# A change to a kernel

A Trainium2 kernel in raw Bass. Each change is traced through the code before it is run; then its result is given, and at the end why.

## The inputs

From the reference program:

~~~python
D_MODEL = 1024
BATCH = 1
SEQ = 256
DEPTH = 1
HEAD_DIM = 64
MIX_WIDTH = D_MODEL
FOX_WIDTH = MIX_WIDTH // 2
SB_WIDTH = MIX_WIDTH - FOX_WIDTH
N_FOX_HEADS = FOX_WIDTH // HEAD_DIM
N_SB_HEADS = SB_WIDTH // HEAD_DIM
IN_PROJ_WIDTH = 3 * FOX_WIDTH + 3 * SB_WIDTH + N_FOX_HEADS
Q_BLOCK = 128
N_MEM = 256
N_XATTN_HEADS = 4
XATTN_HEAD_DIM = D_MODEL // N_XATTN_HEADS
N_GROUPS = 4
EXPERTS_PER_GROUP = 4
N_EXPERTS = N_GROUPS * EXPERTS_PER_GROUP
TOP_K_IN_GROUP = 2
D_FF_EXPERT = D_MODEL // 4
EPS = 1e-6
DEPTH_2 = 2
GRID_W = 64
CTX_LEN = 256
F_GROUPS = 4
F_GROUP_DIM = D_MODEL // 16
F_WIDTH = F_GROUPS * F_GROUP_DIM
M_HEADS = 4
M_HEAD_DIM = 3 * D_MODEL // 32
M_WIDTH = M_HEADS * M_HEAD_DIM
M_CHUNK = 64
K_CONV = 5
A_HEADS = 4
A_NOPE = 64
A_ROPE = 32
A_V = 3 * D_MODEL // 32
A_WIDTH = A_HEADS * A_V
Q_LORA = D_MODEL // 4
KV_LORA = D_MODEL // 8
ROPE_THETA = 10000.0
MLP_HIDDEN = 4 * D_MODEL
MIX_WIDTH_2 = F_WIDTH + M_WIDTH + A_WIDTH
_drawn_inputs = setup_inputs
def setup_inputs(seed=0):
    out = dict(first_inputs(seed))
    for name, value in second_inputs(seed + 1).items():
        if name != "x":
            out[name + "_2"] = value
    return out
def setup_inputs(seed=0):
    import zlib
    import numpy as np
    out = dict(_drawn_inputs(seed))
    spreads = {}
    factors = {'norm_fox_out': 2.827,
     'norm_sb_out': 2.868,
     'norm_xattn': 8.0,
     'norm_mem': 8.0,
     'norm_ffn': 3.016,
     'b_router_group': 64.0,
     'b_router_expert': 6.702,
     'norm_final': 2.692,
     'g_norm1_2': 8.0,
     'g_norm2_2': 4.611,
     'g_mlstm_2': 27.814,
     'g_q_norm_2': 8.0,
     'g_kv_norm_2': 8.0}
    for name, (base, spread) in spreads.items():
        noise = np.random.default_rng([zlib.crc32(name.encode()), seed]).standard_normal(out[name].shape)
        drawn = base * np.exp(spread * noise) if base else spread * noise
        out[name] = __import__('jax').numpy.asarray(drawn.astype(out[name].dtype))
    for name, factor in factors.items():
        out[name] = (out[name] * factor).astype(out[name].dtype)
    return out
~~~

## The kernel

This version passes the check below. Parts that the changes do not touch are left out, as marked.

~~~python
from contextlib import ExitStack
import numpy as np
import concourse.bass as bass
from concourse import mybir
F32 = mybir.dt.float32
F32R = mybir.dt.float32r
ALU = mybir.AluOpType
ACT = mybir.ActivationFunctionType
AX_X = mybir.AxisListType.X
P = 128
D = 1024
KT = D // P
T = 256
TB = T // P
NF = 8
HD = 64
NX = 4
NE = 16
NL = 2
MH = 4
MD = 96
# ... lines 22 to 24 left out
EPS = 1e-6
# ... lines 26 to 29 left out
CTX, LAT, ALL = slice(0, T), slice(T, 2 * T), slice(0, 2 * T)
# ... lines 31 to 45 left out
MC = MT // 2
# ... lines 47 to 51 left out
for _l in range(NL):
# ... lines 53 to 56 left out
for _name, _n in _COLS:
    COL[_name] = (_at, _n)
    _at += _n
N_COLS = _at
# ... lines 61 to 69 stand in the diff
NORM, SQ_AT, ADD_AT, STEPS, HALVES = {}, {}, {}, {}, {}
_sq = _add = 0
for _i, (_name, _steps, _halves) in enumerate(NORM_LIST):
    NORM[_name], STEPS[_name], HALVES[_name] = _i, _steps, _halves
    SQ_AT[_name], ADD_AT[_name] = _sq, _add
    _sq += _steps
# ... lines 76 to 81 stand in the diff
for _name, _n in U_STEPS:
    U_AT[_name] = _at
    _at += _n
_HEAD_STEPS = (6, 7, 8, 9)
V_AT, V_N = {}, {}
_at = 0
for _name, _n in U_STEPS:
# ... lines 89 to 98 stand in the diff
    if name in V_N:
        return "u_v", V_AT[name] + V_N[name]
    if name == "fin1":
        return "fin1_tile", KT
    return "norm_out", OUT_NORMS.index(name) + 1
N_UNIT = 2 * NE
UNIT_TURN = 4
N_TURN = 3 * UNIT_TURN
MOE_TURNS = N_UNIT // UNIT_TURN - 1
def moe_pieces():
    order = [("gate", 0), ("up", 0)]
    for n in range(N_UNIT):
        if n + 1 < N_UNIT:
            order += [("gate", n + 1), ("up", n + 1)]
        order.append(("down", n))
# ... lines 114 to 122 stand in the diff
UNITS = [("fox", h, None) for h in range(NF)] + [("xat", h, None) for h in range(NX)]
for _l in range(NL):
    if _l == 0:
        UNITS += [(f"mctx{_l}", h, None) for h in range(MH)]
    UNITS += [(f"mlat{_l}", h, q) for h in range(MH) for q in range(TB)]
# ... lines 128 to 130 left out
class Jobs:
    def __init__(self):
        self.first, self.engines, self.counted = {}, [], []
    def add(self, phase, count, engine, counted=True):
# ... lines 135 to 151 left out
for _l in range(NL):
# ... lines 153 to 160 left out
def build(nc, w_stream, mod_stream, c_rows, ml_dram, table_in, small_in, x_in, mem_in, ctx_in, out):
    with ExitStack() as stack:
        sems = {}
        def S(name):
            if name not in sems:
                sems[name] = stack.enter_context(nc.semaphore(name))
            return sems[name]
        base = (nc.sbuf_base + 31) // 32 * 32
        top = [0]
        def at(name, shape, off, dtype=F32):
# ... lines 171 to 178 left out
        res = at("res", [P, KT, 2 * T], take(KT * 2 * T))
        uh_at = take(KT * 2 * T)
        uh = at("uh", [P, KT, 2 * T], uh_at, F32R)
        ul_at = take(KT * 2 * T)
        ul = at("ul", [P, KT, 2 * T], ul_at, F32R)
        uv = at("uv", [P, KT, 2 * T], ul_at)
        sq_at = take(5 * 512)
        sq = at("sq", [P, 5, 512], sq_at)
# ... lines 187 to 193 left out
        rstd = at("rstd", [P, 2 * T], take(2 * T))
        small = at("small", [P, 256], take(256))
        modv = at("modv", [P, 192], take(192))
        gmod = at("gmod", [P, 2 * NL, 16], take(64))
        macc = at("macc", [P, 2 * UNIT_TURN], take(16))
# ... lines 199 to 212 left out
        spent = at("spent", [P, 4, T], w0 + 12288)
# ... lines 214 to 237 left out
        hl = at("hl", [P, MC, 512], w0 + 8192, F32R)
        rt = small[:, 96:224].rearrange("p (b c) -> p b c", b=TB)
        emax = small[:, 96:128].rearrange("p (d q h) -> p d q h", d=2, q=4)
# ... lines 241 to 246 stand in the diff
        rows = [rows_buf[32 * d:32 * d + MH] for d in range(2)]
        pair = [stack.enter_context(nc.psum_tensor(f"pair{i}", [P, 1024], F32)) for i in range(4)]
        bank = [pair[i // 2][:, 512 * (i % 2):512 * (i % 2) + 512] for i in range(8)]
# ... lines 250 to 254 left out
        def tab(name, rows=P):
            a, n = COL[name]
            return table[0:rows, a:a + n]
# ... lines 258 to 263 left out
        def norm_bank(name):
            return bank[3 if name == "fox" else 7]
        class Chain:
            def __init__(self, eng, name):
                self.eng, self.sem, self.n, self.more = eng, S(name), 0, None
            def link(self, ins):
                ins.then_inc(self.sem, 1)
                self.n += 1
                self.eng.wait_ge(self.sem, self.n if self.more is None else self.more + self.n)
# ... lines 273 to 277 left out
        def full(eng, phase, j=0):
            n = JOBS.number(phase, j)
            eng.wait_ge(S("job_full"), JOBS.full(n))
# ... lines 281 to 298 left out
        def ml_tiles(l, kb, d):
            if kb >= 2:
                return {(2, 0): [2, 3], (2, 1): [2], (3, 0): [3], (3, 1): [2, 3]}[kb, d]
            ctx = {(0, 0): [0, 1], (0, 1): [0], (1, 0): [1], (1, 1): [0, 1]}[kb, d]
# ... lines 303 to 315 left out
        def _(sp):
# ... lines 317 to 336 left out
        def _(pool):
# ... lines 338 to 357 left out
            pool.wait_ge(S("job_full"), JOBS.full(JOBS.number("xkv", 7)))
            mod_loads(0)
            def row_load(l, h, k):
# ... lines 361 to 363 left out
                pool.dma_start(rb(l, h, k, cols), ml_dram[l, :, h, cols].rearrange("(o d) t -> o d t", o=1)
                               .to_broadcast([P, 2, cols.stop - cols.start])).then_inc(S(f"rb_in{h}_{k}"), 16)
            for l in range(NL):
# ... lines 367 to 374 left out
                pool.wait_ge(S("job_full"), JOBS.full(JOBS.number(f"va_{l}", 3)))
# ... lines 376 to 387 left out
                for j in range(2):
                    pool.wait_ge(S("u_l"), U_AT[f"y_{l}"] + MH + j + 1)
# ... lines 390 to 393 left out
                if l + 1 < NL:
                    pool.wait_ge(S("job_full"), JOBS.full(JOBS.number(f"out_{l}", 0)))
                    mod_loads(l + 1)
                    pool.wait_ge(S("mod_used"), (l + 2) * N_MOD)
                    pool.dma_start(lw[:, :], small_in[l + 1]).then_inc(S(f"lw_in{l + 1}"), 16)
        @block.scalar
        def _(act):
# ... lines 401 to 416 left out
            def square(name, t, src, p, n, after=True):
                if t == 0 and name not in LOOPED:
                    dst = sq[0:p, 3, 0:n]
                else:
                    dst = sq[0:p, t % 2, 0:n]
                    if t >= 3:
                        act.wait_ge(S("norm_add"), ADD_AT[name] + t - 2)
# ... lines 424 to 438 stand in the diff
                for hi, v, bias in parts:
                    if bias is None:
                        last = act.activation(hi, v, ACT.Copy)
                    else:
                        last = act.activation(hi, v, ACT.Identity, bias=bias)
                last.then_inc(S("u_h"), 1)
# ... lines 445 to 465 left out
            def log1p_rows(src, dst, sem_in, count, sem_out):
# ... lines 467 to 469 left out
                act.activation(dst, dst, ACT.Ln, bias=1.0).then_inc(S(sem_out), 1)
# ... lines 471 to 477 left out
            round_tiles("mix", LAT)
            act.activation(c_work[:, 0, :], tab("c16", 16), ACT.Exp, scale=-1.0).then_inc(S("c_exp"), 1)
            for s in range(8):
                split(S_QK + 2 * s + 1 + AHEAD)
                b = full(act, "qk", s)
                scale = HD ** -0.5 if s in (0, 1, 4, 5) else 1.0
                emptied(act.activation(qk[:, 2 * s:2 * s + 2, :], b[:, :].rearrange("p (a t) -> p a t", a=2), ACT.Copy,
                                       scale=scale), "act")
# ... lines 486 to 491 left out
                    round_tiles("mem", CTX)
# ... lines 493 to 499 left out
            for i in range(NF + 1):
                if i < NF:
# ... lines 502 to 504 left out
                    dst = kx[:, 2 * i:2 * i + 2, :] if i < 4 else vx[:, :, (i - 4) * T:(i - 3) * T]
# ... lines 506 to 508 left out
            for h in range(NF + 1):
                if h < NF:
# ... lines 511 to 516 left out
                    act.activation(t[:, 0, :], t[:, 0, :], ACT.Ln, bias=1.0).then_inc(S("sb_ln"), 1)
                if h >= 1:
                    g = h - 1
                    act.wait_ge(S("sb_arg"), g + 1)
                    act.activation(sbt[g % 2][:, 3, :], sbt[g % 2][:, 2, :], ACT.Exp).then_inc(S("sb_w"), 1)
# ... lines 522 to 530 left out
            round_tiles("fox", LAT, 4)
            round_tiles("sb", LAT, 4)
# ... lines 533 to 540 left out
            round_tiles("xattn", LAT)
            for s in range(4):
                split(S_XQ + 2 * s + 1 + AHEAD)
                b = full(act, "xq", s)
                emptied(act.activation(qx[:, 2 * s:2 * s + 2, :], b[:, :].rearrange("p (a t) -> p a t", a=2), ACT.Copy,
                                       scale=256 ** -0.5), "act")
            for i in range(NX + 2):
# ... lines 548 to 551 left out
                if i >= 2:
                    j = 2 * (i - 2)
                    round_u("xo", i - 2, [(uh[:, j:j + 2, LAT], uv[:, j:j + 2, LAT], None)],
                            ("sm_out", UNIT0["xat"] + i - 1))
# ... lines 556 to 561 stand in the diff
            act.wait_ge(S("rt_max"), 1)
            for b in range(TB):
                act.activation(rt[:, b, 24:28], rt[:, b, 0:4], ACT.Exp, bias=rt[:, b, 20:21],
# ... lines 565 to 570 stand in the diff
                               ACT.Copy).then_inc(S("gate_in"), 1)
            split(S_MOE + 2)
            def moe_unit(i, k):
                a, p = k + 1, 2 + 3 * k
                if k >= 0:
                    split_turn(i, N_TURN, S_MOE, p + 3, p + 3)
                act.wait_ge(S("moe_gate"), i * UNIT_TURN + (a + 1))
                act.activation(eg[:, a % 2, :], bank[4 + a % 2][:, 0:T], ACT.Silu).then_inc(S("moe_silu"), 1)
                split_turn(i, N_TURN, S_MOE, p + 4, p + 4)
                act.wait_ge(S("moe_v"), i * UNIT_TURN + (a + 1))
                act.activation(hidh[:, a % 2, :], eg[:, a % 2, :], ACT.Copy).then_inc(S("moe_hi"), 1)
                split_turn(i, N_TURN, S_MOE, p + 5, p + 5)
            moe_unit(0, -1)
            with act.Fori(0, MOE_TURNS) as i:
                for k in range(UNIT_TURN):
                    moe_unit(i, k)
            for k in range(UNIT_TURN - 1):
                moe_unit(MOE_TURNS, k)
# ... lines 589 to 605 stand in the diff
                    round_u(name, k, parts)
            for l in range(NL):
# ... lines 608 to 622 stand in the diff
                    if j == 7:
                        act.activation(kr[64:64 + RD, :], b[MD:MD + RD, :], ACT.Copy)
                    if j < 4 and l:
# ... lines 626 to 639 left out
                for j in range(8):
                    cc = cols if j < 4 else ALL
                    act.wait_ge(S("conv_sum"), 8 * l + j + 1)
                    act.activation(qc[:, j, cc], qc[:, j, cc], ACT.Silu).then_inc(S("conv_done"), 1)
# ... lines 644 to 651 left out
                wait_emptied(act, f"ckv_{l}", 0)
# ... lines 653 to 719 left out
                def exps(h, kb):
                    t = 4 * (l * MH + h) + kb
                    for d in range(2):
# ... lines 723 to 729 left out
                        act.activation(sq[:, 2 * (kb % 2) + d, c], rb(l, h, kb % 2, c)[:, d, :], ACT.Exp,
                                       bias=gcol[:, d, kb, h:h + 1]).then_inc(S("ml_e"), 1)
# ... lines 732 to 805 left out
        def _(pe):
            begun = []
# ... lines 808 to 813 left out
            def claim(phase, j=0):
                n = JOBS.number(phase, j)
                if n >= 4:
                    sem, count = JOBS.emptied(n - 4)
                    pe.wait_ge(S(sem), count)
                return bank[n % 4]
            def parts(n):
                pe.wait_ge(S("w_lo"), n + 1)
                if n:
                    begun.append(n)
# ... lines 824 to 826 left out
            def prod(o, n, j, xh, xl, start, stop, m=P, nr=P, **flags):
                h, lo = (w[0:nr, n % RING, j * P:j * P + m] for w in (wh, wl))
                mm(o, h, xh, start=start, stop=False, **flags)
                mm(o, h, xl, start=False, stop=False, **flags)
                return mm(o, lo, xh, start=False, stop=stop, **flags)
# ... lines 832 to 838 left out
            def turn_over(count, b):
                for _ in range(count):
                    pe.matmul(bank[b], spin[:, 0:P], spin[:, :], start=True, stop=True)
            def norm(name, p, n):
                before, after, spare = SPIN.get(name, (0, 0, 0))
                turn_over(before, spare)
                if STEPS[name] > 1:
                    end = ADD_AT[name] + STEPS[name] - (0 if name in LOOPED else 1)
                    pe.wait_ge(S("norm_add"), end)
                else:
                    pe.wait_ge(S("norm_sq"), SQ_AT[name] + 1)
                for j in range(HALVES[name]):
                    last = mm(norm_bank(name)[0:p, 0:n], ones[0:p, 0:p], sq[0:p, 3, j * n:(j + 1) * n],
                              start=(j == 0), stop=(j == HALVES[name] - 1))
                last.then_inc(S("norm_ms"), 1)
                turn_over(after, spare)
            def together(ready, n, outs):
                parts(n)
                pe.wait_ge(S("w_lo"), n + 3)
                for k in range(KT):
                    pe.wait_ge(S("u_l"), U_AT[ready] + k + 1)
                    for j, (o, m, cc, begins, signal) in enumerate(outs):
                        if k == KT - 1 and j:
                            begun.append(n + j)
                        last = prod(o, n + j, k, uh[:, k, cc], ul[:, k, cc], k == 0 and begins, k == KT - 1, m=m,
                                    skip_group_check=True)
                        if k == KT - 1 and signal:
                            last.then_inc(S(signal), 1)
# ... lines 867 to 883 left out
            def token_major(phase, j, n, c0):
                b = claim(phase, j)
                for p in range(2):
                    parts(n + p)
                    for tb in range(TB):
                        for k in range(4):
                            t = slice(c0 + tb * P, c0 + (tb + 1) * P)
                            last = prod_t(b[:, tb * T:(tb + 1) * T], n + p, k * T, T, uh[:, 4 * p + k, t],
                                          ul[:, 4 * p + k, t], p + tb + k == 0, p == 1 and k == 3,
                                          skip_group_check=True)
# ... lines 894 to 1028 left out
            pe.wait_ge(S("norm_rstd"), NORM["fox"] + 1)
# ... lines 1030 to 1042 left out
            for s in range(4):
                linear("xo", s, S_XO + 2 * s, LAT, ready="xo" if s == 0 else None)
            norm("ffn", P, T)
            few_rows(S_RT, bank[6], LAT, "ffn").then_inc(S("rt_logits"), 1)
            pe.wait_ge(S("rt_rows"), 1)
            for b in range(TB):
# ... lines 1049 to 1055 stand in the diff
                    pe.wait_ge(S("gate_in"), e - 1)
                for j in range(2):
                    for b in range(TB):
                        w = 96 + 64 * b + 44 + 2 * e + j
# ... lines 1060 to 1063 left out
            for j in range(4):
                b = claim("moe_y", j)
                for k in range(2):
                    mm(b[:, k * T:(k + 1) * T], hidl[:, 0, 0:P], uh[:, k, LAT], start=(k == 0), stop=False,
                       skip_group_check=True)
# ... lines 1069 to 1077 left out
            def down(i, a, p, final=False):
                pe.wait_ge(S("moe_lo"), i * UNIT_TURN + (a + 2))
                parts_turn(i, N_TURN, p)
                for o in range(KT):
                    last = prod(bank[(y0 + o // 2) % 4][:, (o % 2) * T:(o % 2 + 1) * T], p, o, hidh[:, a % 2, :],
# ... lines 1083 to 1088 stand in the diff
                    gate_up(i, k + 1, S_MOE + 2 + 3 * k)
                    down(i, k, S_MOE + 4 + 3 * k)
            for k in range(UNIT_TURN - 1):
# ... lines 1092 to 1103 stand in the diff
                    parts(p)
# ... lines 1105 to 1114 stand in the diff
                for s in range(4):
                    parts(p0 + 8 + s)
                    for tb in range(4):
                        for k in range(2):
                            t = slice(tb * P, (tb + 1) * P)
                            last = prod_t(banks[tb][:, 0:384], p0 + 8 + s, k * 384, 384, uh[:, 2 * s + k, t],
# ... lines 1121 to 1139 left out
                pe.wait_ge(S("norm_rstd"), NORM[f"cq_{l}"] + 1)
                norm(norm_ckv, P, 512)
                pe.wait_ge(S("norm_out"), normed(f"cq_{l}")[1])
# ... lines 1143 to 1156 left out
                pe.wait_ge(S("norm_out"), normed(f"ckv_{l}")[1])
# ... lines 1158 to 1166 left out
                for s in range(n // T):
# ... lines 1168 to 1175 left out
                    for ft in range(2):
                        b = claim(f"fy{s}_{l}", ft)
                        wait_emptied(pe, f"fa{s}_{l}", ft)
# ... lines 1179 to 1201 left out
                def values(h, kb):
                    kk = 4 * (l * MH + h) + kb
                    pe.wait_ge(S("ml_p"), kk + 1)
                    for d in range(2):
                        b = bank[mlb(l, 2 * (h % 2) + d)]
                        for q in ml_tiles(l, kb, d):
                            opens = kb == 0 and q == ml_tiles(l, 0, d)[0]
                            last = mm(b[:, q * (MD + 1):(q + 1) * (MD + 1)], sq[:, 2 * (kb % 2) + d, q * P:(q + 1) * P],
                                      mv[:, kb, h, :], start=opens, stop=(kb == 3),
                                      skip_group_check=True)
# ... lines 1212 to 1257 left out
                for half, name in enumerate("ab"):
# ... lines 1259 to 1281 left out
                    ready = 2 + MC * (2 * l + half)
# ... lines 1283 to 1297 left out
        def _(dve):
            ch = Chain(dve, "dve_step")
            tt, ts, stt = dve.tensor_tensor, dve.tensor_scalar, dve.scalar_tensor_tensor
# ... lines 1301 to 1311 left out
            def add_square(name, t, p, n):
                first = 0 if name in LOOPED else 1
                dve.wait_ge(S("norm_sq"), SQ_AT[name] + t + 1)
                if t > first:
                    dve.wait_ge(S("norm_add"), ADD_AT[name] + t - first)
                tt(sq[0:p, 3, 0:n], sq[0:p, 3, 0:n], sq[0:p, t % 2, 0:n], ALU.add).then_inc(S("norm_add"), 1)
            def add_squares(name, n):
                for t in range(1, STEPS[name]):
                    add_square(name, t, P, n)
            def rest(name, i, parts):
                dve.wait_ge(S("u_h"), U_AT[name] + i + 1)
                for lo, v, hi, shift in parts:
                    if shift is None:
                        last = tt(lo, v, hi.bitcast(F32), ALU.subtract)
                    else:
                        last = stt(lo, v, shift, hi.bitcast(F32), ALU.add, ALU.subtract)
                last.then_inc(S("u_l"), 1)
            def norm(name, steps):
                dve.wait_ge(S("norm_rstd"), NORM[name] + 1)
                done = []
                for i, (parts, lows) in enumerate(steps):
                    for o, src, g, r in parts:
                        last = stt(o, src, g, r, ALU.mult, ALU.mult)
                    last.then_inc(S("u_v"), 1)
                    done.append(lows)
                    if i >= 2:
                        rest(name, i - 2, done[i - 2])
                for i in range(max(0, len(done) - 2), len(done)):
                    rest(name, i, done[i])
                return last
# ... lines 1342 to 1382 left out
            norm_tiles("mix", res, "g_mix", LAT, LAT)
# ... lines 1384 to 1395 left out
            def mod_tiles(n, spent_to):
                for _ in range(n):
                    g = mod_at[0]
                    k = g % 2
                    dve.wait_ge(S(f"mod_in{k}"), 16 * (g // 2 + 1))
                    if g:
                        dve.wait_ge(S("mod_used"), g)
                    dot(0, k, 1, modv[:, 2 * g + 1:2 * g + 2], spent_to)
                    mod_last(0, k, 0, modv[:, 2 * g:2 * g + 1]).then_inc(S("mod_used"), 1)
                    mod_at[0] += 1
# ... lines 1406 to 1410 left out
                    norm_tiles("mem", res, "g_mem", CTX, CTX)
            split(S_V + AHEAD)
            dve.wait_ge(S("fox_f_full"), 1)
            ts(crow[:, 0, :], bank[6][0:NF, 0:T], tab("b_forget", NF), None, ALU.add).then_inc(S("fox_f"), 1)
# ... lines 1415 to 1421 left out
            tt(crow_r[:, 1, :], crow[:, 4, :], crow_r[:, 0, :].bitcast(F32), ALU.subtract).then_inc(S("fox_c"), 1)
            dve.tensor_copy(ident_r[:, :], ident).then_inc(S("fox_c"), 1)
            dve.tensor_copy(spin[:, :], tab("m_le")).then_inc(S("fox_c"), 1)
# ... lines 1425 to 1432 left out
            for h in range(NF + 2):
                if h < NF:
                    t = sbt[h % 2]
                    dve.wait_ge(S("sb_ln"), h + 1)
                    stt(t[:, 1, :], bank[4 + h % 2][:, :], 0.0, t[:, 0, :], ALU.max,
                        ALU.add).then_inc(S("sb_softplus"), 1)
                    dve.wait_ge(S("sb_softplus"), h + 1)
                    logs = t[:, 1, :].rearrange("p (k t) -> p k t", k=2)
                    stt(logs, m_ge[:, :, 0:T], 0.0, logs, ALU.is_ge, ALU.mult).then_inc(S("sb_log"), 1)
                if 1 <= h <= NF:
                    g = h - 1
                    dve.wait_ge(S("sb_t"), g + 1)
                    tt(sbt[g % 2][:, 2, :].rearrange("p (k t) -> p k t", k=2),
                       bank[6][:, :].rearrange("p (k t) -> p k t", k=2), m_ge[:, :, 0:T],
                       ALU.add).then_inc(S("sb_arg"), 1)
# ... lines 1448 to 1456 left out
                if h == 6:
                    dve.wait_ge(S("norm_rstd"), NORM["fox"] + 1)
                    g = tab("g_fox")
                    for j in range(4):
                        stt(uv[:, j, LAT], heads[:, j, :], g[:, j:j + 1], rstd[:, 0:T], ALU.mult,
                            ALU.mult).then_inc(S("u_v"), 1)
# ... lines 1463 to 1466 left out
            norm("sb", [([(uv[:, 4 + j, LAT], heads[:, 4 + j, :], g[:, j:j + 1], rstd[:, 0:T])],
                         [(ul[:, 4 + j, LAT], uv[:, 4 + j, LAT], uh[:, 4 + j, LAT], None)]) for j in range(4)])
            def add_to_res(phase, name, first, mods):
                for s in range(4):
                    split(first + 2 * s + 1 + AHEAD - (s == 3))
# ... lines 1472 to 1483 stand in the diff
                split(S_XQ + 2 * s + 1 + AHEAD)
                if s < MOD_XQ:
                    mod_tiles(1, spent[:, :, :])
            a = UNIT0["xat"]
            for i in range(NX + 3):
# ... lines 1489 to 1494 stand in the diff
                    j = 2 * (i - 3)
                    rest("xo", i - 3, [(ul[:, j:j + 2, LAT], uv[:, j:j + 2, LAT], uh[:, j:j + 2, LAT], None)])
# ... lines 1497 to 1502 stand in the diff
                return col.to_broadcast([P, TB, n])
            tmp, tmp2, oh2, picked = spare(80, 4), spare(48, 4), spare(224, 4), spare(16, 16)
            w4 = tab("w4").rearrange("p (b c) -> p b c", b=TB)
# ... lines 1506 to 1517 left out
            ts(nbest, best, -1.0, None, ALU.mult).then_inc(S("rt_max"), 1)
# ... lines 1519 to 1529 left out
            tt(diff, m2, m1, ALU.subtract).then_inc(S("rt_diff"), 1)
# ... lines 1531 to 1534 left out
            ch.link(tt(wb, wa, e2, ALU.mult))
            tt(tmp2, oh2, over(wb), ALU.mult)
            ch.link(tt(tmp, oh1, over(wa), ALU.mult))
            ch.link(tt(tmp, tmp, tmp2, ALU.add))
# ... lines 1539 to 1550 stand in the diff
                dve.wait_ge(S("moe_silu"), i * UNIT_TURN + (a + 1))
                tt(e_a, e_a, gates[:, bass.ds(i * 2 + a // 2, 1), :].rearrange("p a t -> p (a t)"),
                   ALU.mult).then_inc(S("moe_eg"), 1)
                split_turn(i, N_TURN, S_MOE, p + 4, p + 4)
# ... lines 1555 to 1566 stand in the diff
                if which:
                    dve.wait_ge(S(f"mod_in{g % 2}"), i * (8 * UNIT_TURN) + 16 * (g // 2 + 1))
                    dve.wait_ge(S("mod_used"), i * UNIT_TURN + g)
                    if k == 0:
                        dve.wait_ge(S("macc_out"), i + 1)
                    dot(0, g % 2, 1, macc[:, 2 * k + 1:2 * k + 2], spent[:, :, :])
                else:
                    mod_last(0, g % 2, 0, macc[:, 2 * k:2 * k + 1]).then_inc(S("mod_used"), 1)
            def mod_keep(i):
                dve.wait_ge(S("mod_used"), i * UNIT_TURN + (MOD_MOE + UNIT_TURN))
                dve.tensor_copy(modv[:, bass.ds(i * (2 * UNIT_TURN) + 2 * MOD_MOE, 2 * UNIT_TURN)],
                                macc[:, :]).then_inc(S("macc_out"), 1)
            moe_unit(0, -1)
            with dve.Fori(0, MOE_TURNS) as i:
# ... lines 1581 to 1617 stand in the diff
                off = 0 if (k2 == 0 or l == 0) else T
                steps = []
# ... lines 1620 to 1629 stand in the diff
                norm(f"n{k2 + 1}_{l}", steps)
            for l in range(NL):
# ... lines 1632 to 1642 stand in the diff
                    ri, rf = slice(32 * d, 32 * d + MH), slice(64 + 32 * d, 64 + 32 * d + MH)
                    ts(rows[d][:, 0, :], bank[4][ri, :], bg[ri, :], None, ALU.add)
                    ts(rows[d][:, 1, :], bank[4][rf, :], bg[rf, :], None, ALU.add).then_inc(S("ml_f"), 1)
# ... lines 1646 to 1650 left out
                def gate_rows(d):
# ... lines 1652 to 1668 left out
                    ts(rr[:, 3, :], rr[:, 3, :], -1.0, None, ALU.mult).then_inc(S("ml_rows"), 1)
                taps = tab(f"conv_{l}", MD).rearrange("p (h t) -> p h t", h=8)
                def conv(j):
                    wait_emptied(dve, f"mqk_{l}", j)
                    segs = slice(0, 2) if (l == 0 or j >= 4) else slice(1, 2)
                    cc = cols if j < 4 else ALL
# ... lines 1675 to 1681 left out
                for j in range(16):
                    split(p0 + j + AHEAD)
                    if j in (2, 3):
# ... lines 1685 to 1690 stand in the diff
                split(p0 + 20 + AHEAD)
                g = tab(f"g_qn_{l}")
                dve.wait_ge(S("norm_rstd"), NORM[f"cq_{l}"] + 1)
# ... lines 1694 to 1696 left out
                dve.wait_ge(S("norm_rstd"), NORM[f"ckv_{l}"] + 1)
                stt(ckv[:, :], ckv[:, :], tab(f"g_kvn_{l}"), rstd[:, :], ALU.mult, ALU.mult).then_inc(S("norm_out"), 1)
# ... lines 1699 to 1725 left out
                def args(h, kb):
# ... lines 1727 to 1729 left out
                    dve.wait_ge(S(f"rb_in{h}_{kb % 2}"), 16 * (l + 1))
                    for d in range(2):
# ... lines 1732 to 1736 left out
                        tt(a, a, masks[d][:, kb % 2, w], ALU.add).then_inc(S("ml_arg"), 1)
# ... lines 1738 to 1903 left out
def pack(inputs):
    f = {k: np.asarray(v) for k, v in inputs.items()}
    def fm(w, c0, c1, width=P, at=0):
# ... lines 1907 to 1952 left out
        for half in range(2):
# ... lines 1954 to 1984 left out
        for half in range(2):
# ... lines 1986 to 2007 left out
    mods = np.stack([f["w_mod_2"][l][:, t * P:(t + 1) * P].T for l, t in MOD_ORDER])
    small = np.zeros((NL, P, N_LCOLS), np.float32)
# ... lines 2010 to 2012 left out
        for k2 in (1, 2):
# ... lines 2014 to 2043 left out
~~~

## The check

Each version is built for the chip and then run in the instruction-level simulator with its race detector on. The run must end, and the outputs must be finite and agree with the reference within bounds. A version can fail by a data race, a semaphore race, a deadlock, NaN or inf, wrong values, a read of memory that it has not written, or a refusal by the build. The simulator fills memory that was never written with NaN and refuses most reads of bytes that still belong to an earlier tile.

## Change 1, to the kernel above

~~~diff
--- before.py
+++ after.py
@@ -61,9 +61,12 @@
 N_EARLY = COL[_COLS[EARLY][0]][0]
 LCOL = {"uq": (0, 768), "ukv": (768, 640)}
 N_LCOLS = 1408
-NORM_LIST = [("mix", 4, 2), ("mem", 4, 2), ("fox", 2, 2), ("sb", 2, 2), ("xattn", 4, 2), ("ffn", 4, 2), ("fin1", 4, 2)]
+NORM_LIST = [("mix", 4, 2), ("mem", 4, 2), ("fox", 2, 2), ("sb", 2, 2), ("xattn", 4, 2), ("ffn", 4, 2), ("ctx", 4, 2),
+             ("n1_0", 4, 2), ("fin1", 4, 2)]
 for _l in range(NL):
-    NORM_LIST += [(f"n1_{_l}", 8, 1), (f"cq_{_l}", 2, 1) if _l == 0 else (f"cq_{_l}", 1, 2), (f"ckv_{_l}", 1, 1)]
+    if _l:
+        NORM_LIST += [(f"n1_{_l}", 8, 1)]
+    NORM_LIST += [(f"cq_{_l}", 2, 1) if _l == 0 else (f"cq_{_l}", 1, 2), (f"ckv_{_l}", 1, 1)]
     NORM_LIST += [(f"n2_{_l}", 8, 1)]
 NORM_LIST += [("fin2", 8, 1)]
 LOOPED = ("n1_1", "fin2")
@@ -76,6 +79,8 @@
     _add += _steps if _name in LOOPED else _steps - 1
 U_STEPS = [("mix", 8), ("mem", 8), ("fox", 4), ("sb", 4), ("xattn", 8), ("xo", 4), ("ffn", 8)]
 for _l in range(NL):
+    if _l == 0:
+        U_STEPS += [("c1_0", 8)]
     U_STEPS += [(f"n1_{_l}", 8), (f"y_{_l}", 10), (f"n2_{_l}", 8)]
 U_AT = {}
 _at = 0
@@ -89,10 +94,10 @@
     V_AT[_name] = _at
     V_N[_name] = 0 if _name == "xo" else len(_HEAD_STEPS) if _name.startswith("y_") else _n
     _at += V_N[_name]
-SPIN = {"mix": (0, 19, 6), "sb": (5, 5, 6), "xattn": (6, 8, 6), "ffn": (6, 8, 6), "fin1": (24, 0, 4),
-        "n1_0": (34, 17, 5), "n2_0": (7, 17, 5), "n1_1": (18, 17, 6), "n2_1": (5, 8, 5)}
+SPIN = {"mix": (0, 19, 6), "sb": (5, 5, 6), "xattn": (6, 8, 6), "ffn": (6, 8, 6),
+        "n2_0": (7, 17, 5), "n1_1": (18, 17, 6), "n2_1": (5, 8, 5)}
 TAIL_SPIN = (6, 8)
-OUT_NORMS = [_name for _name, _, _ in NORM_LIST if _name not in V_N and _name != "fin1"]
+OUT_NORMS = [_name for _name, _, _ in NORM_LIST if _name not in V_N and _name not in ("fin1", "ctx")]
 def value_count(name, step):
     return V_AT[name] + (_HEAD_STEPS.index(step) if name.startswith("y_") else step) + 1
 def normed(name):
@@ -114,9 +119,9 @@
     return order
 N_MOD = 48
 MOD_SB = range(1, 7)
-MOD_OUT, MOD_XQ, MOD_XO = 4, 4, 2
-MOD_MOE = len(MOD_SB) + MOD_OUT + MOD_XQ + MOD_XO
-assert MOD_MOE + N_UNIT == N_MOD
+MOD_OUT, MOD_XQ, MOD_XAT, MOD_XO = 4, 4, 1, 3
+MOD_MOE = len(MOD_SB) + MOD_OUT + MOD_XQ + MOD_XAT + MOD_XO
+assert MOD_MOE + N_UNIT - 2 == N_MOD
 MOD_ORDER = [(0, t) for t in range(N_MOD)]
 for _h in range(2):
     MOD_ORDER += [(1, t) for t in range(16 + 16 * _h, 32 + 16 * _h)] + [(1, t) for t in range(8 * _h, 8 * _h + 8)]
@@ -241,6 +246,7 @@
         hden = small[:, 128:136].rearrange("p (d q) -> p d q", d=2)
         hvar = small[:, 136:140]
         hroot = small[:, 140:144]
+        gsum, gcomb, eps2 = small[:, 232:240], small[:, 240:248], small[:, 248:249]
         prob = [sq[:, i, :] for i in range(2)]
         probT = [sq[:, 2 + i, :] for i in range(2)]
         fa = sq[:, 0:2, :].rearrange("p a (b c) -> p a b c", b=TB)
@@ -424,15 +430,16 @@
                 if len(src.shape) == 3:
                     dst = dst.rearrange("p (a t) -> p a t", a=src.shape[1])
                 act.activation(dst, src, ACT.Square).then_inc(S("norm_sq"), 1)
-            def root(name, p, n, width):
+            def root(name, p, n, width, dst=None, eps=None):
                 i = NORM[name]
                 act.wait_ge(S("norm_ms"), i + 1)
-                if i:
+                if i and name not in ("ctx", "n1_0", "fin1"):
                     sem, count = normed(NORM_LIST[i - 1][0])
                     act.wait_ge(S(sem), count)
-                ch.link(act.activation(rstd[0:p, 0:n], norm_bank(name)[0:p, 0:n], ACT.Ln, bias=tab("eps")[0:p],
-                                       scale=1.0 / width))
-                act.activation(rstd[0:p, 0:n], rstd[0:p, 0:n], ACT.Exp, scale=-0.5).then_inc(S("norm_rstd"), 1)
+                dst = rstd[0:p, 0:n] if dst is None else dst
+                ch.link(act.activation(dst, norm_bank(name)[0:p, 0:n], ACT.Ln,
+                                       bias=tab("eps")[0:p] if eps is None else eps, scale=1.0 / width))
+                act.activation(dst, dst, ACT.Exp, scale=-0.5).then_inc(S("norm_rstd"), 1)
             def round_u(name, i, parts, ready=None):
                 sem, count = ready or ("u_v", value_count(name, i))
                 act.wait_ge(S(sem), count)
@@ -556,6 +563,9 @@
             added_squares("ffn", "xo", S_XO)
             round_tiles("ffn", LAT)
             split(S_RT + AHEAD)
+            act.wait_ge(S("ctx_in"), 16)
+            for t in range(4):
+                square("ctx", t, res[:, 2 * t:2 * t + 2, CTX], P, 512)
             act.wait_ge(S("rt_logits"), 1)
             act.activation(logit_rows[0:20, :], bank[6][0:20, 0:T], ACT.Identity,
                            bias=tab("b_route", 20)).then_inc(S("rt_rows"), 1)
@@ -565,6 +575,10 @@
                                accum_out=rt[:, b, 21:22])
             act.wait_ge(S("rt_diff"), 1)
             act.activation(rt[:, :, 22:23], rt[:, :, 23:24], ACT.Exp).then_inc(S("rt_exp"), 1)
+            ch.link(act.activation(gsum, tab("g_fin1"), ACT.Square))
+            ch.link(act.activation(gsum, gsum, ACT.Ln, bias=tab("eps")))
+            ch.link(act.activation(gsum, gsum, ACT.Exp, scale=0.5))
+            root("ctx", P, T, D, rstd[:, T:2 * T])
             for e in range(NE // 2):
                 act.wait_ge(S("gate_full"), e + 1)
                 act.activation(gates[:, 2 * e:2 * e + 2, :], bank[4 + e % 2][:, :].rearrange("p (a t) -> p a t", a=2),
@@ -589,17 +603,36 @@
             split_turn(MOE_TURNS, N_TURN, S_MOE, N_TURN + 2, N_TURN + 2)
             act.preload_act_table_set("natural_log_exp_and_others")
             hi_at[0] = S_L + AHEAD
-            for t in range(4):
+            def round_ctx(k):
+                round_u("c1_0", k, [(uh[:, k, CTX], uv[:, k, CTX], modv[:, 2 * k + 1:2 * k + 2])])
+            def weighted_square(t):
                 wait_emptied(act, "moe_y", t)
-                square("fin1", t, res[:, 2 * t:2 * t + 2, LAT], P, 512)
-            root("fin1", P, T, D)
+                dst = sq[:, t % 2 if t else 3, :]
+                if t >= 3:
+                    act.wait_ge(S("norm_add"), ADD_AT["n1_0"] + t - 2)
+                for j in range(2):
+                    last = act.activation(dst[:, j * T:(j + 1) * T], res[:, 2 * t + j, LAT], ACT.Square,
+                                          scale=gsum[:, 2 * t + j:2 * t + j + 1])
+                last.then_inc(S("norm_sq"), 1)
+            for k in range(3):
+                round_ctx(k)
+            weighted_square(0)
+            weighted_square(1)
+            round_ctx(3)
+            weighted_square(2)
+            round_ctx(4)
+            weighted_square(3)
+            for k in range(5, KT):
+                round_ctx(k)
+            act.wait_ge(S("eps2_set"), 1)
+            root("n1_0", P, T, D, eps=eps2)
             def round_mod(l, k2):
                 first = l * 48 + (0 if k2 == 0 else 24)
                 name = f"n{k2 + 1}_{l}"
                 for k in range(KT):
                     parts = []
                     for which, cols in ((0, LAT), (1, CTX)):
-                        if k2 == 1 and l == NL - 1 and which == 1:
+                        if which and (k2 == 1 and l == NL - 1 or k2 == 0 and l == 0):
                             continue
                         c = 2 * (first + k) + which
                         parts.append((uh[:, k, cols], uv[:, k, cols], modv[:, c:c + 1]))
@@ -608,15 +641,16 @@
                 cols = lin_cols(l)
                 n = cols.stop - cols.start
                 p0 = S_L + l * LAYER_PIECES + 1
+                if l:
+                    root(f"n1_{l}", P, 2 * T, D)
+                round_mod(l, 0)
                 if l == 0:
-                    act.wait_ge(S("ctx_in"), 16)
-                    for k in range(KT):
-                        act.wait_ge(S("fin1_tile"), k + 1)
-                        square("n1_0", k, res[:, k, :], P, 512)
-                root(f"n1_{l}", P, 2 * T, D)
-                round_mod(l, 0)
+                    for t in range(4):
+                        square("fin1", t, res[:, 2 * t:2 * t + 2, LAT], P, 512)
                 for j in range(8):
                     split(p0 + j + AHEAD)
+                    if l == 0 and j == 3:
+                        root("fin1", P, T, D, sq[:, 2, 0:T])
                     if j in (1, 2):
                         log1p_rows(rows[j - 1][:, 1, :], rows[j - 1][:, 2, :], "ml_f", 2 * l + j, "ml_ln")
                     b = full(act, f"mqk_{l}", j)
@@ -1049,7 +1083,8 @@
                 last = pe.transpose(bank[6][:, T + b * 32:T + b * 32 + 20], logit_rows[0:20, b * P:(b + 1) * P],
                                     ident[0:20, 0:20])
             last.then_inc(S("rt_full"), 1)
-            turn_over(20, 5)
+            norm("ctx", P, T)
+            turn_over(16, 5)
             pe.wait_ge(S("rt_gate"), 1)
             for e in range(NE // 2):
                 if e >= 2:
@@ -1083,6 +1118,7 @@
                                 hidl[:, a % 2, :], False, False, skip_group_check=True)
                     if final and o % 2:
                         last.then_inc(S("moe_down"), 1)
+            pe.wait_ge(S("norm_rstd"), NORM["ctx"] + 1)
             gate_up(0, 0, S_MOE)
             with pe.Fori(0, MOE_TURNS) as i:
                 for k in range(UNIT_TURN):
@@ -1092,12 +1128,12 @@
                 gate_up(MOE_TURNS, k + 1, S_MOE + 2 + 3 * k)
                 down(MOE_TURNS, k, S_MOE + 4 + 3 * k)
             down(MOE_TURNS, UNIT_TURN - 1, S_MOE + N_TURN - 1, final=True)
-            norm("fin1", P, T)
             for l in range(NL):
                 cols = lin_cols(l)
                 n = cols.stop - cols.start
                 p0 = S_L + l * LAYER_PIECES + 1
-                norm(f"n1_{l}", P, 2 * T)
+                if l:
+                    norm(f"n1_{l}", P, 2 * T)
                 def tiles_of(phase, j, p, width, cc):
                     b = claim(phase, j)
                     w = cc.stop - cc.start
@@ -1105,10 +1141,38 @@
                     for k in range(KT):
                         last = prod(b[0:width, 0:w], p, k, uh[:, k, cc], ul[:, k, cc], k == 0, k == KT - 1, m=width)
                     finish(last)
-                b = [claim(f"mqk_{l}", j) for j in range(2)]
-                together(f"n1_{l}", p0 - 1, [(bank[4][:, :], P, ALL, True, "ml_g_full"),
-                                             (b[0][0:MD, 0:n], MD, cols, True, "job_full"),
-                                             (b[1][0:MD, 0:n], MD, cols, True, "job_full")])
+                if l == 0:
+                    outs = [(lambda: bank[4], P, "ml_g_full"), (lambda: claim("mqk_0", 0)[0:MD, :], MD, "job_full"),
+                            (lambda: claim("mqk_0", 1)[0:MD, :], MD, "job_full")]
+                    parts(p0 - 1)
+                    pe.wait_ge(S("w_lo"), p0 + 2)
+                    def half(ready, cc, j, k):
+                        o, m, _ = outs[j]
+                        pe.wait_ge(S("u_l"), U_AT[ready] + k + 1)
+                        return prod(o[:, cc], p0 - 1 + j, k, uh[:, k, cc], ul[:, k, cc], k == 0, k == KT - 1, m=m,
+                                    skip_group_check=True)
+                    for j in range(3):
+                        outs[j] = (outs[j][0](),) + outs[j][1:]
+                        for k in range(3):
+                            half("c1_0", CTX, j, k)
+                    for k in range(3, KT):
+                        if k == 5:
+                            norm("n1_0", P, T)
+                        for j in range(3):
+                            half("c1_0", CTX, j, k)
+                    for k in range(KT):
+                        for j in range(3):
+                            if k == KT - 1 and j:
+                                begun.append(p0 - 1 + j)
+                            last = half("n1_0", LAT, j, k)
+                            if k == KT - 1:
+                                last.then_inc(S(outs[j][2]), 1)
+                    norm("fin1", P, T)
+                else:
+                    b = [claim(f"mqk_{l}", j) for j in range(2)]
+                    together(f"n1_{l}", p0 - 1, [(bank[4][:, :], P, ALL, True, "ml_g_full"),
+                                                 (b[0][0:MD, 0:n], MD, cols, True, "job_full"),
+                                                 (b[1][0:MD, 0:n], MD, cols, True, "job_full")])
                 for j in range(2, 8):
                     tiles_of(f"mqk_{l}", j, p0 + j, MD if j < 7 else P, cols if j < 4 else ALL)
                 banks = [claim(f"mv_{l}", j) for j in range(4)]
@@ -1472,12 +1536,13 @@
                     b = full(dve, phase, s)
                     r = res[:, 2 * s:2 * s + 2, LAT]
                     emptied(tt(r, b[:, :].rearrange("p (a t) -> p a t", a=2), r, ALU.add), "dve")
-                    if s < mods:
+                    if s < mods - 1:
                         mod_tiles(1, spent[:, :, :])
                     if s >= 2:
                         add_square(name, s - 1, P, 512)
                 add_square(name, 3, P, 512)
                 split(first + 7 + AHEAD)
+                mod_tiles(1, spent[:, :, :])
             add_to_res("out1", "xattn", S_OUT, MOD_OUT)
             norm_tiles("xattn", res, "g_xattn", LAT, LAT)
             for s in range(4):
@@ -1489,6 +1554,8 @@
                 if i < NX:
                     neg_max(a + i)
                     divide(a + i)
+                if i == 1:
+                    mod_tiles(MOD_XAT, spent[:, :, :])
                 if 2 <= i < NX + 2:
                     out_of(a + i - 2)
                 if i >= 3:
@@ -1497,6 +1564,7 @@
             add_to_res("xo", "ffn", S_XO, MOD_XO)
             norm_tiles("ffn", res, "g_ffn", LAT, LAT)
             split(S_RT + AHEAD)
+            add_squares("ctx", 512)
             def spare(a, n):
                 return small[:, a:a + TB * n].rearrange("p (b c) -> p b c", b=TB)
             def over(col, n=4):
@@ -1539,12 +1607,20 @@
             for g in range(4):
                 last = tt(weights[:, :, 4 * g:4 * g + 4], tmp, over(ones_g[:, :, g:g + 1]), ALU.mult)
             last.then_inc(S("rt_gate"), 1)
+            ts(eps2, tab("eps"), EPS, None, ALU.mult).then_inc(S("eps2_set"), 1)
+            dve.wait_ge(S("mod_used"), MOD_MOE)
+            ch.link(tt(modv[:, 0:32], modv[:, 0:32], tab("b_mod")[:, 0:32], ALU.add))
+            ch.link(stt(gmod[:, 0, :], modv[:, 16:32], 1.0, tab("g1_0"), ALU.add, ALU.mult))
+            ch.link(tt(gcomb.rearrange("p (k o) -> p k o", o=1),
+                       gmod[:, 0, :].rearrange("p (k o) -> p k o", o=2)[:, :, 0:1],
+                       tab("g_fin1").rearrange("p (k o) -> p k o", o=1), ALU.mult))
             ts(hidl[:, 0, 0:P], ones, 0.0, None, ALU.mult).then_inc(S("moe_lo"), 1)
             dve.memset(modv[:, 2 * N_MOD:4 * N_MOD], 0.0).then_inc(S("macc_out"), 1)
             split(S_MOE + 2)
             dve.wait_ge(S("gate_in"), NE // 2)
-            def moe_unit(i, k):
+            def moe_unit(i, k, mods=True):
                 a, p = k + 1, 2 + 3 * k
+                mods = mods and k >= 0
                 e_a = eg[:, a % 2, :]
                 if k >= 0:
                     split_turn(i, N_TURN, S_MOE, p + 3, p + 3)
@@ -1555,12 +1631,12 @@
                 dve.wait_ge(S("moe_up"), i * UNIT_TURN + (a + 1))
                 dve.wait_ge(S("moe_eg"), i * UNIT_TURN + (a + 1))
                 tt(e_a, bank[6 + a % 2][:, 0:T], e_a, ALU.mult).then_inc(S("moe_v"), 1)
-                if k >= 0:
+                if mods:
                     mod_sum(i, k, 1)
                 dve.wait_ge(S("moe_hi"), i * UNIT_TURN + (a + 1))
                 tt(hidl[:, a % 2, :], e_a, hidh[:, a % 2, :].bitcast(F32), ALU.subtract).then_inc(S("moe_lo"), 1)
                 split_turn(i, N_TURN, S_MOE, p + 5, p + 5)
-                if k >= 0:
+                if mods:
                     mod_sum(i, k, 0)
             def mod_sum(i, k, which):
                 g = MOD_MOE + k
@@ -1581,37 +1657,51 @@
                 for k in range(UNIT_TURN):
                     moe_unit(i, k)
                 mod_keep(i)
-            for k in range(UNIT_TURN - 1):
+            for k in range(2):
                 moe_unit(MOE_TURNS, k)
+            dve.wait_ge(S("mod_used"), N_MOD)
+            dve.tensor_copy(modv[:, 2 * N_MOD - 4:2 * N_MOD], macc[:, 0:4]).then_inc(S("macc_out"), 1)
+            moe_unit(MOE_TURNS, 2, mods=False)
             split_turn(MOE_TURNS, N_TURN, S_MOE, N_TURN + 2, N_TURN + 2)
-            for which in (1, 0):
-                mod_sum(MOE_TURNS, UNIT_TURN - 1, which)
-            mod_keep(MOE_TURNS)
             dve.wait_ge(S("macc_out"), MOE_TURNS + 2)
             lo_at[0] = S_L + AHEAD
+            def ctx_tile(k):
+                stt(uv[:, k, CTX], res[:, k, CTX], gmod[:, 0, 2 * k + 1:2 * k + 2], rstd[:, T:2 * T], ALU.mult,
+                    ALU.mult).then_inc(S("u_v"), 1)
+            def ctx_rest(k):
+                rest("c1_0", k, [(ul[:, k, CTX], uv[:, k, CTX], uh[:, k, CTX], modv[:, 2 * k + 1:2 * k + 2])])
+            dve.wait_ge(S("norm_rstd"), NORM["ctx"] + 1)
+            ctx_tile(0)
+            ctx_tile(1)
+            ctx_rest(0)
+            ctx_tile(2)
+            ctx_rest(1)
+            ctx_rest(2)
             for s in range(4):
                 dve.wait_ge(S("moe_down"), s + 1)
                 b = bank[JOBS.number("moe_y", s) % 4]
                 r = res[:, 2 * s:2 * s + 2, LAT]
                 emptied(tt(r, b[:, :].rearrange("p (a t) -> p a t", a=2), r, ALU.add), "dve")
-                if s >= 2:
-                    add_square("fin1", s - 1, P, 512)
-            add_square("fin1", 3, P, 512)
+            ctx_tile(3)
+            ctx_tile(4)
+            ctx_rest(3)
+            ctx_rest(4)
+            for t in range(1, 4):
+                add_square("n1_0", t, P, 512)
+            ctx_tile(5)
+            ctx_tile(6)
+            ctx_rest(5)
+            ctx_tile(7)
+            ctx_rest(6)
+            ctx_rest(7)
             def mod_bias(l):
-                m = modv[:, 2 * N_MOD * l:2 * N_MOD * (l + 1)]
-                ch.link(tt(m, m, tab("b_mod")[:, 2 * N_MOD * l:2 * N_MOD * (l + 1)], ALU.add))
-                for k2 in range(2):
+                m0 = 32 if l == 0 else 0
+                m = modv[:, 2 * N_MOD * l + m0:2 * N_MOD * (l + 1)]
+                ch.link(tt(m, m, tab("b_mod")[:, 2 * N_MOD * l + m0:2 * N_MOD * (l + 1)], ALU.add))
+                for k2 in range(2 * l == 0, 2):
                     c = 2 * (l * 48 + 8 + 24 * k2)
                     ch.link(stt(gmod[:, 2 * l + k2, :], modv[:, c:c + 16], 1.0, tab(f"g{k2 + 1}_{l}"),
                                 ALU.add, ALU.mult))
-            mod_bias(0)
-            dve.wait_ge(S("norm_rstd"), NORM["fin1"] + 1)
-            g = tab("g_fin1")
-            for j in range(KT):
-                stt(res[:, j, LAT], res[:, j, LAT], g[:, j:j + 1], rstd[:, 0:T], ALU.mult,
-                    ALU.mult).then_inc(S("fin1_tile"), 1)
-                if j >= 3:
-                    add_square("n1_0", j - 2, P, 512)
             def norm_mod(l, k2):
                 g = gmod[:, 2 * l + k2, :]
                 first = l * 48 + (0 if k2 == 0 else 24)
@@ -1620,10 +1710,13 @@
                 for k in range(KT):
                     vals, lows = [], []
                     for which, cols in ((0, LAT), (1, CTX)):
-                        if off and which:
+                        if which and (off or k2 == 0 and l == 0):
                             continue
-                        vals.append((uv[:, k, cols], res[:, k, cols], g[:, 2 * k + which:2 * k + which + 1],
-                                     rstd[:, cols.start - off:cols.stop - off]))
+                        if k2 == 0 and l == 0:
+                            vals.append((uv[:, k, cols], res[:, k, cols], gcomb[:, k:k + 1], rstd[:, 0:T]))
+                        else:
+                            vals.append((uv[:, k, cols], res[:, k, cols], g[:, 2 * k + which:2 * k + which + 1],
+                                         rstd[:, cols.start - off:cols.stop - off]))
                         c = 2 * (first + k) + which
                         lows.append((ul[:, k, cols], uv[:, k, cols], uh[:, k, cols], modv[:, c:c + 1]))
                     steps.append((vals, lows))
@@ -1632,11 +1725,10 @@
                 cols = lin_cols(l)
                 n = cols.stop - cols.start
                 p0 = S_L + l * LAYER_PIECES + 1
-                if l == 0:
-                    for t in (6, 7):
-                        add_square("n1_0", t, P, 512)
                 norm_mod(l, 0)
                 split(p0 + 3)
+                if l == 0:
+                    add_squares("fin1", 512)
                 bg = tab(f"b_g_{l}")
                 for d in range(2):
                     dve.wait_ge(S("ml_g_full"), l + 1)
@@ -1685,6 +1777,13 @@
                         gate_rows(j - 2)
                     if 2 <= j < 10:
                         conv(j - 2)
+                    if l == 0 and j == 10:
+                        mod_bias(0)
+                        dve.wait_ge(S("norm_rstd"), NORM["fin1"] + 1)
+                    if l == 0 and 10 <= j < 14:
+                        for k in (2 * j - 20, 2 * j - 19):
+                            stt(res[:, k, LAT], res[:, k, LAT], tab("g_fin1")[:, k:k + 1], sq[:, 2, 0:T], ALU.mult,
+                                ALU.mult).then_inc(S("fin1_tile"), 1)
                 split(p0 + 18 + AHEAD)
                 if l == 0:
                     add_squares("cq_0", 512)
~~~

### Trace

1. The hunks in order.
 - `NORM_LIST`: adds `ctx` and moves `n1_0` ahead of `fin1` with 4 steps. This moves the `norm_sq`, `norm_add`, `norm_ms` and `norm_rstd` counts.
 - `U_STEPS`: adds `c1_0`, 8 steps of `u_v`, `u_h`, `u_l`. `SPIN` and `OUT_NORMS` are trimmed.
 - The `MOD_*` counts change.
 - `small[:, 232:249]` gets `gsum`, `gcomb`, `eps2`.
 - `root` gains `dst` and `eps`.
 - Scalar: `ctx` squares, `gsum`, the `ctx` root, `round_ctx`, weighted squares, then `fin1` squares and root inside layer 0.
 - Tensor: `norm("ctx")` in bank 7, a wait before MoE, and layer 0's first three products in CTX and LAT halves (bank 4 and two claimed banks).
 - Vector: a moved mod tile, `add_squares("ctx")`, `gcomb`, a shorter MoE tail, `ctx_tile`/`ctx_rest`, `fin1` adds after `split(p0 + 3)`, `fin1_tile` at j 10..13.

2. Mod counts. 6 + 4 + 4 + 1 + 3 = 18, and 18 + 32 - 2 = 48, as asserted. `add_to_res` with mods 4 does s = 0, 1, 2 and one more; with 3 it does s = 0, 1 and one more. The loop does 28 tiles and the last turn k = 0, 1, so `mod_used` reaches 48. The last `mod_keep` ends at column 8*6 + 36 + 8 = 92, and the new copy fills 92:96. `macc_out` is 1 + 7 + 1 = 9 = `MOE_TURNS + 2`. Closed.

3. Algebra. `gsum` is sqrt(g² + eps), so a weighted square is x²(g² + eps). With `eps2` = eps² the root holds mean(x²g²) + eps(mean x² + eps), which is exactly what two chained RMS norms give. `gcomb` multiplies the even (LAT) columns of `gmod` by `g_fin1`. The new columns start at 232, just past `spare(224, 4)`, which ends there. Closed for the printed users of `small`.

4. Can the `ctx` norm stall or collide? Scalar squares t = 0..2 freely, and t = 3 waits for the first `ctx` add. Vector reaches `add_squares("ctx", 512)` after the same `split(S_RT + AHEAD)` that Scalar finishes before its squares, so it proceeds. Tensor then writes bank 7, Scalar reads it, and `pe.wait_ge(S("norm_rstd"), NORM["ctx"] + 1)` holds MoE's use of bank 7 until that read ends. The place where `ctx_in` is issued is left out, so nothing rests on it.

5. PSUM halves. CTX runs k = 0..7 before LAT's `start` at k = 0. The Trainium skill (PSUM) says `first_mm` clears bits over the bank, not data. The finished CTX sums therefore survive. `n1_0` sums go to bank 7, a different bank. The lazy `claim` waits for the `moe_y` emptying, which Vector does after `ctx_rest(2)` without needing Tensor. Closed.

6. `u_*` order. Vector issues c1_0 tiles 0..7 and rests 0..7 before any `n1_0` tile, and Scalar rounds 0..7 before `round_mod(0, 0)`. In the middle, `ctx_rest(3)` needs `round_ctx(3)`, which follows `weighted_square(0)` and `weighted_square(1)`. These need only the emptied moe_y 0 and 1, already issued. `weighted_square(3)` waits for the first `n1_0` add, which Vector reaches after `ctx_rest(4)`, and `round_ctx(4)` precedes that square. No cycle here.

7. How far are the weight pieces split when layer 0 starts? MoE uses pieces S_MOE..S_MOE+95: the last `down` takes `S_MOE + N_TURN - 1` in turn 7, which is 84 + 11 = 95. So S_L = S_MOE + 96. The last split on both engines is `N_TURN + 2`, piece 84 + 14 = 98 = S_L + 2. With `p0 = S_L + 1` that is p0 + 1. The next line sets `hi_at[0]` and `lo_at[0]` to `S_L + AHEAD`, fitting AHEAD = 3 as the next piece. Tensor's wait for `w_lo` p0 + 2 = S_L + 3 pieces is then met, so `norm("n1_0")` is reached.

8. Scalar in layer 0 after the change, in program order: `round_mod(l, 0)`; then `square("fin1", t, ...)` for t = 0..3; only then `for j in range(8): split(p0 + j + AHEAD)`. `round_mod` holds only `round_u` calls. In `square`, t = 3 executes `act.wait_ge(S("norm_add"), ADD_AT[name] + t - 2)`, that is ADD_AT["fin1"] + 1. After the three `n1_0` adds the counter stands at exactly ADD_AT["fin1"], because `n1_0` precedes `fin1` in the list. Scalar stops until Vector performs the first `fin1` add.

9. Vector in layer 0: `norm_mod(l, 0)`; `split(p0 + 3)`; then `if l == 0: add_squares("fin1", 512)`. Its low parts stand at piece p0 + 1, so `split(p0 + 3)` must make low parts of p0 + 2 and p0 + 3. Can it do so without Scalar? The split's body is left out, but Scalar keeps `hi_at` and Vector `lo_at`, Tensor reads `wh` and `wl`-like halves through `w_lo`, and the activations' printed `rest` forms a low part as value minus rounded high part after waiting on the high part. A low weight part likewise needs Scalar's high part. Scalar makes the high parts of p0 + 2 and p0 + 3 at j = 0, after the squares.

10. Could another convention for split bounds open the cycle? Whether a bound is inclusive or not, the MoE tail covers at most p0 + 1 and `split(p0 + 3)` includes at least p0 + 2. Before the change Scalar had no norm_add wait between `round_mod` and its j loop, so its split at j = 0 released Vector. The moved squares put that wait in front. The loop is Scalar t = 3, then Vector's fin1 add, then Vector's split, then Scalar's split. Tensor cannot help: `norm("fin1")` waits for the same adds.

11. Remaining places, briefly. `sq[:, 2, 0:T]` holds the `fin1` root until `fin1_tile`, and the `cq_0` root waits for `fin1_tile` 8 through `normed`. The `cq_0` adds come after j = 13 on Vector, so that is ordered. Nothing printed fails before layer 0.

12. Forecast. Numbers, banks and counters up to layer 0 close. The `fin1` squares on Scalar and the `fin1` adds after Vector's `split(p0 + 3)` wait on each other on every schedule, with the hidden split body the only assumption. The expected failure is a deadlock at the start of layer 0.

Verdict before the run: it deadlocks (chance of passing: 10 in 100).

### Result

The version deadlocked.

~~~text
DeadlockException: Deadlock detected!
simulate(): machine quiescent with 17 timeline(s) still parked — deadlock:
  Core 0: DVE waits for ACT, ACT waits for DVE.
  The program has branches, so an instruction said to be still to come may never run.
  Core 0: DVE is stuck at I-10640 (TensorTensor, kernel.py:1368): w_hi (Sem147) is 165 and must be >= 166. ACT I-1274 (Activation, kernel.py:413) would add 1, but comes 2 instructions after I-1271, where ACT is stuck; 92 more instructions would add to it.
  Core 0: ACT is stuck at I-1271 (Activation, kernel.py:432): norm_add (Sem144) is 20 and must be >= 21. DVE I-10644 (TensorTensor, kernel.py:1381) would add 1, but comes 2 instructions after I-10640, where DVE is stuck; 23 more instructions would add to it.
  Core 0: PL is stuck at I-282 (DMACopy, kernel.py:376): ml_rows (Sem125) is 0 and must be >= 1. DVE I-10678 (TensorScalarPt
~~~

## Trying a fix

Steps 8 and 9 found it. DVE waits in `split(p0 + 3)` for `w_hi` 166 (stands at 165); ACT waits in the fourth `fin1` square for `norm_add` 21 (stands at 20). The repair must put Vector's `fin1` adds before that split, because they need only Scalar's squares.

~~~diff
--- before.py
+++ after.py
@@ -1727,7 +1727,7 @@
                 p0 = S_L + l * LAYER_PIECES + 1
                 norm_mod(l, 0)
-                split(p0 + 3)
                 if l == 0:
                     add_squares("fin1", 512)
+                split(p0 + 3)
                 bg = tab(f"b_g_{l}")
                 for d in range(2):
~~~

After `norm_mod(0, 0)`, Scalar's first three `fin1` squares need nothing further from Vector, and the first add releases the fourth. Vector then enters `split(p0 + 3)` while Scalar goes on to its j loop and makes the high parts. No count or space changes. What remains is the unrun later code: the `fin1` root in `sq[:, 2, 0:T]`, the late `mod_bias(0)` and hidden users of those bytes. They look ordered, so a pass is likely. Chance of passing: 82 in 100.

The patched version passed the check.

The run confirms the order: with the `fin1` adds ahead of `split(p0 + 3)` the check ends clean; the patched version was not run on a chip. The patch cures the fault and keeps every part of the change. It gives up Vector's splitting ahead of those adds; Tensor's `norm("fin1")` waits for the same adds before the tiles from `j = 2`. The "must" written before the run is too strong: Scalar's squares could instead directly follow its split at `j == 1`.

## Why change 1 failed

The deciding rule comes from the code and the message: neither in-order stream passes a wait whose increment lies behind the other's. Before the change, Vector's last two square adds of `n1_0` stood ahead of `norm_mod(l, 0)` and so ahead of its split, and no Scalar square stood between `round_mod(l, 0)` and the loop that makes the high parts. The Trainium skill's hang page lists an unsatisfiable set of semaphore waits as a cause of hangs, so a chip would hang too (not run).

The trace in hindsight. The forecast was right. Steps 8 to 10 decided it. One reason in step 5 is false: Vector empties moe_y "without needing Tensor". Each emptying follows `dve.wait_ge(S("moe_down"), s + 1)`, which Tensor's final `down` increments; Tensor issues that before the lazy claims, so no cycle arises there. Steps 7 and 9 rested on left-out lines: the value of AHEAD, where S_L lies, and the split body; step 12 is therefore wrong to call the split body the only assumption. The message settles that Vector's split needs Scalar's high part. The patched version passed, which bears out the orders claimed in step 11 for the inputs run. The chained-norm algebra of step 3 recounts correctly, as do the mod counts of step 2.

To carry over. When a block that waits on another engine is moved ahead of a loop that feeds that engine, list what the other engine must still receive from the loop before it reaches the awaited increment.
